# A change to a kernel

A Trainium2 kernel in Tile. Each change is traced through the code before it is run; then its result is given, and at the end why.

## The inputs

From the reference program:

~~~python
D_MODEL = 1024
BATCH = 1
SEQ = 1024
DEPTH = 2
D_MIX = 2 * D_MODEL
W_POOL = D_MIX // 4
W_FFT = D_MIX // 4
W_SSD = D_MIX // 4
W_ATTN = D_MIX - W_POOL - W_FFT - W_SSD
POOL_WINDOWS = (2, 4, 8, 16)
POOL_GC = W_POOL // len(POOL_WINDOWS)
SSD_HEAD_DIM = 64
SSD_HEADS = W_SSD // SSD_HEAD_DIM
SSD_GROUPS = 2
SSD_STATE = 128
CONV_K = 4
CONV_LEFT = 2
CONV_CH = W_SSD + 2 * SSD_GROUPS * SSD_STATE
CHUNK = 128
HEAD_DIM = 64
N_Q_HEADS = W_ATTN // HEAD_DIM
N_KV_HEADS = 2
Q_PER_KV = N_Q_HEADS // N_KV_HEADS
KV_W = N_KV_HEADS * HEAD_DIM
ROPE_AXIS_DIM = HEAD_DIM // 2
ROPE_THETA = 10000.0
GRID_W = 64
BLOCK_Q = CHUNK
N_META = 16
META_PAD = (-N_META) % CHUNK
NORM_EPS = 1e-6
SPLIT_SIZES = (W_POOL, W_POOL, W_FFT, W_FFT, CONV_CH, W_SSD, 2 * SSD_HEADS, W_ATTN, KV_W, KV_W, W_ATTN)
IN_COLS = sum(SPLIT_SIZES)
kernel_name = "hybrid_pool_fourier_ssd_gqa_encoder"
_drawn_inputs = setup_inputs
def setup_inputs(seed: int = 0) -> dict:
    key = jax.random.key(seed)
    ks = jax.random.split(key, 16)
    f32 = jnp.float32
    nrm = lambda k, shape, s: jax.random.normal(k, shape, f32) * s
    x = nrm(ks[0], (BATCH, SEQ, D_MODEL), 1.0)
    meta_tokens = nrm(ks[1], (N_META, D_MODEL), 1.0)
    norm_w = 1.0 + nrm(ks[2], (DEPTH, D_MODEL), 0.02)
    w_in = nrm(ks[3], (DEPTH, D_MODEL, IN_COLS), D_MODEL ** -0.5)
    w_out = nrm(ks[4], (DEPTH, D_MIX, D_MODEL), D_MIX ** -0.5)
    pool_w = nrm(ks[5], (DEPTH, len(POOL_WINDOWS), POOL_GC, POOL_GC), POOL_GC ** -0.5)
    pool_scale = 1.0 + nrm(ks[6], (DEPTH, W_POOL), 0.02)
    fourier_w = nrm(ks[7], (DEPTH, W_FFT, W_FFT), W_FFT ** -0.5)
    conv_w = nrm(ks[8], (DEPTH, CONV_K, CONV_CH), CONV_K ** -0.5)
    conv_b = nrm(ks[9], (DEPTH, CONV_CH), 0.02)
    dt0 = jnp.exp(jax.random.uniform(ks[10], (DEPTH, 2, SSD_HEADS), f32, np.log(1e-3), np.log(1e-1)))
    dt_bias = dt0 + jnp.log(-jnp.expm1(-dt0))
    a_log = jnp.log(jax.random.uniform(ks[11], (DEPTH, 2, SSD_HEADS), f32, 1.0, 16.0))
    d_skip = 1.0 + nrm(ks[12], (DEPTH, SSD_HEADS), 0.1)
    ssd_norm_w = 1.0 + nrm(ks[13], (DEPTH, W_SSD), 0.02)
    q_norm_w = 1.0 + nrm(ks[14], (DEPTH, HEAD_DIM), 0.02)
    k_norm_w = 1.0 + nrm(ks[15], (DEPTH, HEAD_DIM), 0.02)
    return {"x": x, "meta_tokens": meta_tokens, "norm_w": norm_w, "w_in": w_in, "w_out": w_out,
            "pool_w": pool_w, "pool_scale": pool_scale, "fourier_w": fourier_w,
            "conv_w": conv_w, "conv_b": conv_b, "dt_bias": dt_bias, "a_log": a_log,
            "d_skip": d_skip, "ssd_norm_w": ssd_norm_w, "q_norm_w": q_norm_w, "k_norm_w": k_norm_w}
def setup_inputs(seed=0):
    import zlib
    import numpy as np
    out = dict(_drawn_inputs(seed))
    spreads = {}
    factors = {'pool_scale': 8.0, 'conv_b': 2.744, 'ssd_norm_w': 4.53, 'q_norm_w': 8.0, 'k_norm_w': 8.0}
    for name, (base, spread) in spreads.items():
        noise = np.random.default_rng([zlib.crc32(name.encode()), seed]).standard_normal(out[name].shape)
        drawn = base * np.exp(spread * noise) if base else spread * noise
        out[name] = __import__('jax').numpy.asarray(drawn.astype(out[name].dtype))
    for name, factor in factors.items():
        out[name] = (out[name] * factor).astype(out[name].dtype)
    return out
~~~

## The kernel

This version passes the check below. Parts that the changes do not touch are left out, as marked.

~~~python
from contextlib import ExitStack
from itertools import islice
import numpy as np
import concourse.bass as bass
import concourse.tile as tile
from concourse import mybir
from concourse._compat import with_exitstack
F32 = mybir.dt.float32
F32R = mybir.dt.float32r
AF = mybir.ActivationFunctionType
ALU = mybir.AluOpType
AX = mybir.AxisListType
PSUM = bass.MemoryType.PSUM
# ... lines 14 to 16 left out
NM = 16
L = NM + SEQ
DEPTH = 2
EPS = 1e-6
CH = [(0, 348), (348, 346), (694, 346)]
SLOT = 1056
QC = 104
NQ = L // QC
# ... lines 25 to 28 left out
T_UP, T_GP, T_FA, T_FB, T_GF, T_XBC, T_Z, T_Q, T_K, T_V, T_GA = 0, 4, 8, 10, 12, 16, 24, 28, 32, 33, 34
NT = 38
V_NW, V_PS, V_CW, V_CB, V_SN, V_DS, V_QN, V_KN, V_DTB, V_AL = 0, 8, 12, 44, 52, 56, 60, 61, 62, 63
# ... lines 32 to 36 left out
def hybrid_trunk(ctx: ExitStack, tc: tile.TileContext, io, out, depth=DEPTH, taps=None):
    nc = tc.nc
    taps = taps or {}
    def tap(name, ap, idx=None):
        if name in taps:
            nc.sync.dma_start(taps[name] if idx is None else taps[name][idx], ap)
    const = ctx.enter_context(tc.tile_pool(name="const", bufs=1))
    bigp = ctx.enter_context(tc.tile_pool(name="bigp", bufs=1))
    wp = ctx.enter_context(tc.tile_pool(name="wp", bufs=2))
    smp = ctx.enter_context(tc.tile_pool(name="smp", bufs=2))
    psp = ctx.enter_context(tc.tile_pool(name="psp", bufs=2, space=PSUM))
    drp = ctx.enter_context(tc.tile_pool(name="drp", bufs=1, space=DRAM))
    ct = const.tile([128, NC], F32, name="ct")
    nc.sync.dma_start(ct, io["consts"])
    vecs = const.tile([128, DEPTH * NV], F32, name="vecs")
    nc.sync.dma_start(vecs, io["vecs"])
    ident = ct[:, C_ID:C_ID + 128]
    blk = ct[:, C_BLK:C_BLK + 128]
    ones = const.tile([128, 128], F32, name="ones")
    nc.vector.memset(ones, 1.0)
    epst = const.tile([128, 1], F32, name="epst")
    nc.vector.memset(epst, EPS)
    NBIG = 33
    uid = [0]
    def nm(s):
        uid[0] += 1
# ... lines 63 to 69 stand in the diff
    def ps(tag):
        return psp.tile([128, 512], F32, name=nm("ps"), tag=tag, bufs=PSB[tag])
    def f(ap):
        return ap.bitcast(F32)
    def split(hi, lo, src):
        nc.scalar.copy(hi, src)
        nc.vector.tensor_tensor(lo, src, f(hi), op=ALU.subtract)
    def mm3(out_ps, ah, al, bh, bl, start, stop):
        nc.tensor.matmul(out_ps, ah, bh, start=start, stop=False)
        nc.tensor.matmul(out_ps, ah, bl, start=False, stop=False)
        nc.tensor.matmul(out_ps, al, bh, start=False, stop=stop)
    def rstd(ssum, cw, n, tag="n"):
        lt = sm(tag)
        nc.scalar.activation(lt[:, :cw], ssum, AF.Ln, bias=epst, scale=1.0 / n)
        y = sm(tag)
        nc.scalar.activation(y[:, :cw], lt[:, :cw], AF.Exp, scale=-0.5)
        u = sm(tag)
        nc.scalar.activation(u[:, :cw], y[:, :cw], AF.Square)
        nc.vector.scalar_tensor_tensor(u[:, :cw], ssum, n * EPS, u[:, :cw], op0=ALU.add, op1=ALU.mult)
        nc.vector.tensor_scalar(u[:, :cw], u[:, :cw], -0.5 / n, 1.5, op0=ALU.mult, op1=ALU.add)
        nc.vector.tensor_tensor(y[:, :cw], y[:, :cw], u[:, :cw], op=ALU.mult)
# ... lines 91 to 93 left out
    def vec(l, col, n=1):
        return vecs[:, l * NV + col:l * NV + col + n]
    def prenorm(l, h):
        hh = [big(F32R) for _ in range(8)]
        hl = [big(F32R) for _ in range(8)]
        for c0, cw in CH:
            ss = ps("xx")
            for d in range(8):
                sq = sm()
                nc.scalar.activation(sq[:, :cw], h[d][:, c0:c0 + cw], AF.Square)
                nc.tensor.matmul(ss[:, :cw], ones, sq[:, :cw], start=(d == 0), stop=(d == 7))
            rs = rstd(ss[:, :cw], cw, D)
            for d in range(8):
                t = sm()
                nc.vector.scalar_tensor_tensor(t[:, :cw], h[d][:, c0:c0 + cw], vec(l, V_NW + d), rs[:, :cw], op0=ALU.mult, op1=ALU.mult)
                split(hh[d][:, c0:c0 + cw], hl[d][:, c0:c0 + cw], t[:, :cw])
        return hh, hl
    def wsplit(raw, kk, cols=128):
        wh = wp.tile([128, 8, 128], F32R, name=nm("wh"), tag="wh", bufs=2)
        wl = wp.tile([128, 8, 128], F32R, name=nm("wl"), tag="wl", bufs=2)
        split(wh[:, :kk, :cols], wl[:, :kk, :cols], raw)
        return wh, wl
    def wraw(src, kk, cols=128):
        w = wp.tile([128, 8, 128], F32, name=nm("wr"), tag="wr", bufs=2)
        nc.sync.dma_start(w[:, :kk, :cols], src)
        return w[:, :kk, :cols]
    def proj(s, w, evac, cols=128):
        wh, wl = w
        for ci, (c0, cw) in enumerate(CH):
            p = ps("mm")
            for k in range(8):
                mm3(p[:cols, :cw], wh[:, k, :cols], wl[:, k, :cols], s.hh[k][:, c0:c0 + cw], s.hl[k][:, c0:c0 + cw], k == 0, k == 7)
            evac(ci, c0, cw, p[:cols, :cw])
            yield
    def win(l, t):
        return wsplit(wraw(io["w1"][l, t], 8), 8)
    def proj_copy(s, w, off=0):
        t = big()
        yield from proj(s, w, lambda ci, c0, cw, p: nc.scalar.copy(t[:, off + c0:off + c0 + cw], p))
        return t
    def spill(l, s, t0, n, key):
        dst = drp.tile([n, 128, L], F32, name=nm("gd"))
        s.gd[key] = dst
        for i in range(n):
            def evac(ci, c0, cw, p):
                t = sm("s")
                nc.scalar.copy(t[:, :cw], p)
                nc.sync.dma_start(dst[i, :, c0:c0 + cw], t[:, :cw])
            yield from proj(s, win(l, t0 + i), evac)
            yield
    def gate(s, key, i):
        g = big()
        nc.sync.dma_start(g[:, :L], s.gd[key][i])
# ... lines 147 to 176 stand in the diff
        nc.vector.memset(u[:, 0:8], 0.0)
        nc.vector.memset(u[:, 8 + L:16 + L], 0.0)
        yield from proj(s, win(l, T_UP + g), lambda ci, c0, cw, p: nc.scalar.copy(u[:, 8 + c0:8 + c0 + cw], p))
        yield
        gt = gate(s, "p", g)
        yield
        pw = sm()[:, :128]
        nc.sync.dma_start(pw, io["pool_w"][l, g])
        pws = sm(dt=F32R)
        pwh, pwl = pws[:, :128], pws[:, 128:256]
        split(pwh, pwl, pw)
        cur, m = u, 1
        while m < w:
            nxt = big()
            if m == 1:
                a, b = 1, 0
                lo, n = 1, L + 15
            else:
                a, b = m // 2, -(m // 2)
# ... lines 196 to 202 stand in the diff
        if e1:
            nc.vector.tensor_tensor(cur[:, 8 + L - e1:8 + L], cur[:, 8 + L - e1:8 + L], rc[:, 12:12 + e1], op=ALU.mult)
        o = big()
# ... lines 206 to 214 stand in the diff
    def fft_tables(l, s):
        cc = big()
        nc.sync.dma_start(cc[:, :1026], io["cc"])
        t = [big() for _ in range(4)]
        cN = t[2][0:1, 512:512 + 257]
        nc.sync.dma_start(cN, io["cn"])
# ... lines 221 to 223 left out
        nc.sync.dma_start(a[0], io["fw"][l, 0])
        nc.sync.dma_start(a[1], io["fw"][l, 1])
        nc.sync.dma_start(t[2][1:128, 0:512], io["fw"][l, 2, 1:128])
        nc.sync.dma_start(a[3], io["fw"][l, 3])
        nc.sync.dma_start(wn, io["fw"][l, 2, 0:1])
# ... lines 229 to 235 left out
            p = ps("xx")
# ... lines 237 to 242 left out
        for c in range(2):
            p = ps("xx")
# ... lines 245 to 247 left out
            split(o[:, 0:512], o[:, 512:1024], p)
            s.m2.append(o)
        p = ps("xx")
        for m in range(2):
            nc.tensor.matmul(p[0:1, :], cc[:, m * 257 + 256:m * 257 + 257], we[m], start=(m == 0), stop=False)
        nc.tensor.matmul(p[0:1, :], cN[:, 256:257], wn, start=False, stop=True)
        s.mn = big(F32R)[0:1, :1024]
        split(s.mn[:, 0:512], s.mn[:, 512:1024], p[0:1, :])
        yield
    def fft_proj(l, s):
        s.fe, s.fo = [], []
        for i in range(2):
            a = wraw(io["w1"][l, T_FA + i], 8)
            b = wraw(io["w1"][l, T_FB + i], 8)
            e_, o_ = big(), big()
            e = e_[:, :1024].rearrange("p (k c) -> p k c", c=128)
            o = o_[:, :1024].rearrange("p (k c) -> p k c", c=128)
            nc.vector.tensor_tensor(e, a, b, op=ALU.add)
            nc.vector.tensor_tensor(o, a, b, op=ALU.subtract)
            if i == 0:
                nc.vector.tensor_copy(e[:, :, 0:1], a[:, :, 0:1])
                nc.vector.tensor_copy(o[:, :, 0:1], b[:, :, 0:1])
            for kind, w in ((0, e), (1, o)):
                u = yield from proj_copy(s, wsplit(w, 8))
                fo = big()
                if kind == 0:
                    nc.vector.tensor_copy(fo[:, 0:HALF + 1], u[:, 0:HALF + 1])
                    nc.vector.tensor_tensor(fo[:, 1:HALF], u[:, 1:HALF], u[:, HALF + 1:L][:, ::-1], op=ALU.add)
                else:
                    nc.vector.memset(fo[:, 0:1], 0.0)
                    nc.vector.tensor_tensor(fo[:, 1:HALF], u[:, 1:HALF], u[:, HALF + 1:L][:, ::-1], op=ALU.subtract)
                    if i == 0:
                        y = big()[0:1, 0:HALF + 1]
                        nc.vector.tensor_copy(y, u[0:1, 0:HALF + 1])
                        nc.vector.tensor_tensor(y[:, 1:HALF], u[0:1, 1:HALF], u[0:1, HALF + 1:L][:, ::-1], op=ALU.add)
                        ny = big(F32R)
                        s.nyh, s.nyl = ny[0:1, 0:HALF + 1], ny[0:1, 528:528 + HALF + 1]
                        split(s.nyh, s.nyl, y)
                n = HALF + 1 - kind
                r = big(F32R)
                split(r[:, 0:n], r[:, 528:528 + n], fo[:, 0:n])
                (s.fe, s.fo)[kind].append(r)
                yield
    def fft_inner(l, s):
        s.uc, s.us = [], []
        for n in range(5):
            n0 = n * 128
            for kind in range(2):
                nn = min(128, HALF + 1 - kind - n0)
                src, m = ((s.fe, s.m1), (s.fo, s.m2))[kind]
                p = ps("xx")
# ... lines 299 to 306 left out
    def fft_outer(l, s):
        y = [big() for _ in range(4)]
        for ki, (k0, kw) in enumerate(KCH):
# ... lines 310 to 314 left out
            for d in range(4):
                pa, pb = ps("xx"), ps("xx")
# ... lines 317 to 330 left out
        s.fy = y
# ... lines 332 to 335 left out
    def qk_chunk(l, s, wcol, c0, cw, p):
        raw = sm("q")
# ... lines 338 to 340 left out
        ss = ps("xx")
# ... lines 342 to 353 left out
    def att_kv(l, s):
        s.k1 = [big(F32R) for _ in range(2)]
        s.k3 = [big(F32R) for _ in range(2)]
        for v in range(2):
            nc.vector.memset(f(s.k3[v])[64:65, :L], 1.0)
        def evac(ci, c0, cw, p):
            r = qk_chunk(l, s, V_KN, c0, cw, p)
            cs = slice(c0, c0 + cw)
            for v in range(2):
                src = r[64 * v:64 * v + 64, :cw]
                nc.scalar.copy(s.k1[v][0:64, cs], src)
                nc.scalar.copy(s.k1[v][64:128, cs], src)
                nc.vector.tensor_tensor(s.k3[v][0:64, cs], src, f(s.k1[v])[64 * v:64 * v + 64, cs], op=ALU.subtract)
        yield from proj(s, win(l, T_K), evac)
        yield
        vt = yield from proj_copy(s, win(l, T_V))
        s.vt = [big(F32R)[:, :1024].rearrange("p (k v c) -> p k v c", v=2, c=128) for _ in range(2)]
        s.vt.append(wp.tile([128, 1, 2, 128], F32R, name=nm("vt"), tag="vt", bufs=1))
        for k0 in range(0, KT, 4):
            kn = min(4, KT - k0)
            rows = 128 if k0 < 8 else L - 1024
            p = ps("xx")
            for k in range(kn):
                nc.tensor.transpose(p[:rows, k * 128:k * 128 + 128], vt[:, (k0 + k) * 128:(k0 + k) * 128 + rows], ident)
            pv = p[:rows, :kn * 128].rearrange("p (k v c) -> p k v c", v=2, c=64)
            for v in range(2):
                hi = s.vt[k0 // 4][:rows, 0:kn, v, 0:64]
                lo = s.vt[k0 // 4][:rows, 0:kn, v, 64:128]
                split(hi, lo, pv[:, :, v])
        yield
    def att_q(l, s, t):
        s1 = [big(F32R) for _ in range(2)]
        def evac(ci, c0, cw, p):
            r = qk_chunk(l, s, V_QN, c0, cw, p)
            cs = slice(c0, c0 + cw)
            for e in range(2):
                src = r[64 * e:64 * e + 64, :cw]
                hi = s1[e][64 * e:64 * e + 64, cs]
                nc.scalar.copy(hi, src)
                nc.vector.tensor_tensor(s1[e][64 - 64 * e:128 - 64 * e, cs], src, f(hi), op=ALU.subtract)
        yield from proj(s, win(l, T_Q + t), evac)
        s.s1[t] = s1
        yield
    def att_max(l, s, t):
        s1, k1 = s.s1[t], s.k1[t // 2]
        mx = wp.tile([128, KT, 2, 3], F32, name=nm("mx"), tag="mx", bufs=2)
        nc.vector.memset(mx[:, KT - 1], 0.0)
        s.q2[t] = [big(F32R) for _ in range(2)]
        for e in range(2):
            nc.gpsimd.dma_start(s.q2[t][e][0:64, :L], s1[e][64 * e:64 * e + 64, :L])
        for e in range(2):
            for q in range(KT):
                qn = min(128, L - q * 128)
                for ci, (c0, cw) in enumerate(CH):
                    p = ps("sc")
                    nc.tensor.matmul(p[:qn, :cw], s1[e][:, q * 128:q * 128 + qn], k1[:, c0:c0 + cw], start=True, stop=True)
                    nc.vector.tensor_reduce(mx[:qn, q, e, ci:ci + 1], p[:qn, :cw], axis=AX.X, op=ALU.max)
                yield
        mneg = wp.tile([128, KT, 33], F32, name=nm("mneg"), tag="mneg", bufs=2)
        nc.vector.memset(mneg, 0.0)
        for e in range(2):
            nc.vector.tensor_reduce(mneg[:, :, 32 * e], mx[:, :, e], axis=AX.X, op=ALU.max, negate=True)
        for q0 in range(0, KT, 4):
            p = ps("xx")
            n = 0
            for q in range(q0, min(q0 + 4, KT)):
                qn = min(128, L - q * 128)
                nc.tensor.transpose(p[:33, n:n + qn], mneg[:qn, q, :], ident[:qn, :qn])
                n += qn
            for e in range(2):
                nc.scalar.copy(s.q2[t][e][64:65, q0 * 128:q0 * 128 + n], p[32 * e:32 * e + 1, :n])
        yield
    def att_main(l, s, t):
# ... lines 427 to 429 left out
        for c0, cw in CH:
            cs = slice(c0, c0 + cw)
            sums = None
            for e in range(2):
                r = slice(64 * e, 64 * e + 64)
                pv = ps("pv")
                acc = wp.tile([128, 348], F32, name=nm("acc"), tag="acc", bufs=2)
                first = None
                for k in range(KT):
                    kn = min(128, L - k * 128)
                    kr = slice(k * 128, k * 128 + kn)
                    p = ps("sc")
                    nc.tensor.matmul(p[:kn, :cw], k1[:, kr], s1[e][:, cs], start=True, stop=False)
                    nc.tensor.matmul(p[:kn, :cw], k3[0:65, kr], q2[e][0:65, cs], start=False, stop=True)
                    pf = wp.tile([128, 348], F32, name=nm("pf"), tag="pf", bufs=3)
# ... lines 445 to 447 left out
                    nc.vector.tensor_copy(ph[:kn, :cw], pf[:kn, :cw])
                    nc.vector.tensor_tensor(pl[:kn, :cw], pf[:kn, :cw], f(ph)[:kn, :cw], op=ALU.subtract)
                    nc.tensor.matmul(pv[:, :cw], s.vt[k // 4][:kn, k % 4, v, :], ph[:kn, :cw], start=(k == 0), stop=False)
                    nc.tensor.matmul(pv[:, :cw], s.vt[k // 4][:kn, k % 4, v, :], pl[:kn, :cw], start=False, stop=(k == KT - 1))
                    if k == 0:
                        first = pf
                    elif k == 1:
                        nc.gpsimd.tensor_tensor(acc[:, :cw], first[:, :cw], pf[:, :cw], op=ALU.add)
                    else:
                        nc.gpsimd.tensor_tensor(acc[:kn, :cw], acc[:kn, :cw], pf[:kn, :cw], op=ALU.add)
                    yield
                if sums is None:
                    sums = ps("xx")
                nc.tensor.matmul(sums[r, :cw], ones[:, :64], acc[:, :cw], start=True, stop=True)
                top = sm("a")
# ... lines 463 to 471 stand in the diff
        yield
    def ssd_dt(l, s):
        raw = wp.tile([128, 8, 128], F32, name=nm("wr"), tag="wr", bufs=2)
        nc.sync.dma_start(raw[:, :, :40], io["wdt"][l])
        x = big()
        yield from proj(s, wsplit(raw[:, :, :40], 8, 40),
             lambda ci, c0, cw, p: nc.scalar.activation(x[:40, c0:c0 + cw], p, AF.Identity, bias=vec(l, V_DTB)[:40]), cols=40)
        e, u, dt = big(), big(), big()
        R = slice(0, 40)
        nc.scalar.activation(e[R, :L], x[R, :L], AF.Abs)
        nc.scalar.activation(e[R, :L], e[R, :L], AF.Exp, scale=-1.0)
        nc.vector.tensor_scalar(u[R, :L], e[R, :L], 1.0, None, op0=ALU.add)
        nc.vector.scalar_tensor_tensor(e[R, :L], u[R, :L], 1.0, e[R, :L], op0=ALU.subtract, op1=ALU.subtract)
        nc.scalar.activation(u[R, :L], u[R, :L], AF.Ln)
        nc.vector.tensor_tensor(u[R, :L], u[R, :L], e[R, :L], op=ALU.subtract)
        nc.vector.scalar_tensor_tensor(dt[R, :L], x[R, :L], 0.0, u[R, :L], op0=ALU.max, op1=ALU.add)
        a = wp.tile([40, 1], F32, name=nm("a"), tag="a", bufs=1)
        nc.scalar.activation(a, vec(l, V_AL)[R], AF.Exp)
        nc.vector.tensor_scalar(a, a, -1.0, None, op0=ALU.mult)
        da = big()
        nc.vector.tensor_scalar(da[R, :L], dt[R, :L], a, None, op0=ALU.mult)
# ... lines 493 to 495 left out
        t1 = big()
# ... lines 497 to 499 left out
        cs = t1[R, :L].rearrange("p (q t) -> p q t", t=QC)
# ... lines 501 to 504 left out
        nc.vector.tensor_tensor(e3, ce.unsqueeze(2).broadcast_to([40, NQ, QC]), cs, op=ALU.subtract)
        nc.scalar.activation(e[R, :L], e[R, :L], AF.Exp)
        nc.vector.tensor_tensor(t1[64:104, :L], e[R, :L], dt[R, :L], op=ALU.mult)
        ecs = u
        nc.scalar.activation(ecs[R, :L], t1[R, :L], AF.Exp)
        dec = wp.tile([40, NQ], F32, name=nm("dec"), tag="dec", bufs=1)
        nc.scalar.activation(dec, ce, AF.Exp)
        csd = drp.tile([NQ, 2, 8, QC], F32, name=nm("csd"))
        ecd = drp.tile([NQ, 2, 8, QC], F32, name=nm("ecd"))
        ded = drp.tile([2, 8, NQ], F32, name=nm("ded"))
        for i, r in ((0, slice(0, 8)), (1, slice(32, 40))):
            nc.sync.dma_start(csd[:, i].rearrange("q r t -> r q t"), t1[r, :L].rearrange("p (q t) -> p q t", t=QC))
            nc.sync.dma_start(ecd[:, i].rearrange("q r t -> r q t"), ecs[r, :L].rearrange("p (q t) -> p q t", t=QC))
            nc.sync.dma_start(ded[i], dec[r])
        s.csd, s.ecd = csd, ecd
# ... lines 520 to 525 stand in the diff
                base = q
            o = (q - base) * 144
            nc.tensor.transpose(p[:QC, o:o + 104], t1[:104, q * QC:(q + 1) * QC], ident[:104, :104])
            nc.tensor.transpose(p[:QC, o + 104:o + 144], dt[:40, q * QC:(q + 1) * QC], ident[:40, :40])
            if q % 3 == 2 or q == NQ - 1:
# ... lines 531 to 535 left out
                s.tok += [t[:QC, o + 144 * i:o + 144 * i + 144] for i in range(n)]
        yield
    def ssd_conv(l, s, t):
        x = big()
        nc.vector.memset(x[:, 0:2], 0.0)
# ... lines 541 to 547 stand in the diff
        yield
    def ssd_tok(s, q):
        qs = slice(q * QC, (q + 1) * QC)
        px = ps("sc")
        for j in range(4):
            nc.tensor.transpose(px[:QC, j * 128:j * 128 + 128], s.xbc[j][:, qs], ident)
# ... lines 554 to 572 stand in the diff
            d = s.decb[:, i, :, q].rearrange("p (a j) -> p j a", j=4)
            for a in range(2):
# ... lines 575 to 609 stand in the diff
            px, bt = ssd_tok(s, q)
            xx = big()
            xt, xw = xx[:QC, :512], xx[:QC, 512:1024]
            nc.scalar.copy(xt, px[:QC])
# ... lines 614 to 659 stand in the diff
            s.z.append(gate(s, "z", j))
        yield
    def ssd_fin(l, s):
        for c0, cw in CH:
# ... lines 664 to 670 stand in the diff
                nc.tensor.matmul(ss[:, :cw], ones, sq[:, :cw], start=(j == 0), stop=(j == 3))
# ... lines 672 to 678 stand in the diff
        for g in gens:
            for _ in g:
                pass
    def weave(*streams):
        st = [[iter(g), n, 0] for g, n in streams]
        while st:
            x = min(st, key=lambda x: (x[2] + 0.5) / x[1])
            x[2] += 1
            if next(x[0], StopIteration) is StopIteration:
                st.remove(x)
            else:
                yield
# ... lines 691 to 723 stand in the diff
        run(fft_outer(l, s), mark="fft outer")
        run(fft_mix(l, s), mark="fft mix")
# ... lines 726 to 745 stand in the diff
    return b.astype(np.uint32).view(np.float32)
def _constants():
    f32 = np.float32
# ... lines 749 to 760 left out
    sc = 1.0 / np.sqrt(float(L) * 512.0)
# ... lines 762 to 769 left out
    dl = np.zeros((2, 5, 128, 1048), f32)
# ... lines 771 to 778 left out
    rows = np.repeat(np.arange(16, dtype=f32), 64)
    cols = np.tile(np.arange(64, dtype=f32), 16)
    z = np.zeros(NM, f32)
    rows, cols = np.concatenate([z, rows]), np.concatenate([z, cols])
# ... lines 783 to 790 left out
def _layout(i):
# ... lines 792 to 795 left out
    cols = [np.arange(s0, s0 + 128) for s0 in starts]
# ... lines 797 to 801 left out
    cols = np.concatenate(cols)
    w1 = w_in[:, :, cols].reshape(DEPTH, 8, 128, NT, 128).transpose(0, 3, 2, 1, 4)
    perm = np.array([0, 2, 4, 6, 1, 3, 5, 7])
    r40 = np.concatenate([perm] * 4 + [8 + perm])
    wdt = w_in[:, :, o_dt + r40].reshape(DEPTH, 8, 128, 40).transpose(0, 2, 1, 3)
    w2 = a["w_out"].reshape(DEPTH, 4, 4, 128, 8, 128).transpose(0, 1, 4, 3, 2, 5)
    fw = a["fourier_w"]
    rows = np.concatenate([np.arange(256), [256], np.arange(511, 384, -1), np.arange(384, 256, -1)])
# ... lines 810 to 817 left out
    xT = np.concatenate([a["meta_tokens"], a["x"][0]], 0).T
# ... lines 819 to 821 left out
def kernel(**inputs):
# ... lines 823 to 826 left out
    io = {k: nc.dram_tensor(k, v.shape, mybir.dt.from_np(v.dtype), kind="ExternalInput").ap() for k, v in arrays.items()}
# ... lines 828 to 832 left out
~~~

## The check

Each version is built for the chip and then run in the instruction-level simulator with its race detector on. The run must end, and the outputs must be finite and agree with the reference within bounds. A version can fail by a data race, a semaphore race, a deadlock, NaN or inf, wrong values, a read of memory that it has not written, or a refusal by the build. The simulator fills memory that was never written with NaN and refuses most reads of bytes that still belong to an earlier tile. Tile gives a tile its slot at its first write; tiles of one tag take their slots in the order in which the code first writes them, while other ready work may be reordered; a deadlock over slots is found when the kernel is built.

## Change 1, to the kernel above

~~~diff
--- before.py
+++ after.py
@@ -63,7 +63,7 @@
         return f"{s}{uid[0]}"
     def big(dt=F32):
         return bigp.tile([128, SLOT], dt, name=nm("big"), tag="big", bufs=NBIG)
-    SMB = {"n": 5, "q": 5, "s": 2, "a": 3, "c": 2}
+    SMB = {"n": 5, "q": 5, "s": 3, "a": 3, "c": 2}
     def sm(tag="n", dt=F32):
         return smp.tile([128, 348], dt, name=nm("sm"), tag="sm" + tag, bufs=SMB[tag])
     PSB = {"mm": 2, "sc": 3, "pv": 1, "xx": 2}
@@ -147,30 +147,35 @@
         return silu_(g)
     def silu_(t):
         nc.scalar.activation(t[:, :L], t[:, :L], AF.Silu)
+        tc.keep_in_program_order(nc.scalar.preload_act_table_set("natural_log_exp_and_others"))
         return t
     def outproj(l, g, mixed, src, dst, keep=None):
         mh = [big(F32R) for _ in range(4)]
         ml = [big(F32R) for _ in range(4)]
-        for k in range(4):
+        for c0, cw in CH:
+            for k in range(4):
+                split(mh[k][:, c0:c0 + cw], ml[k][:, c0:c0 + cw], mixed[k][:, c0:c0 + cw])
+        for d in range(8):
+            rows = slice(d * 128, d * 128 + 128)
+            wh, wl = wsplit(wraw(io["w2"][l, g, d], 4), 4)
+            if keep is not None and src is not None:
+                nc.sync.dma_start(keep[d][:, :L], src[rows])
             for c0, cw in CH:
-                split(mh[k][:, c0:c0 + cw], ml[k][:, c0:c0 + cw], mixed[k][:, c0:c0 + cw])
-        yield
-        for d in range(8):
-            if keep is not None:
-                ht = keep[d]
-            else:
-                ht = big()
-            if src is not None:
-                nc.sync.dma_start(ht[:, :L], src(d))
-            wh, wl = wsplit(wraw(io["w2"][l, g, d], 4), 4)
-            for c0, cw in CH:
+                if keep is None:
+                    ht = sm("s")[:, :cw]
+                    nc.sync.dma_start(ht, src[rows, c0:c0 + cw])
+                else:
+                    ht = keep[d][:, c0:c0 + cw]
                 p = ps("mm")
                 for k in range(4):
                     mm3(p[:, :cw], wh[:, k], wl[:, k], mh[k][:, c0:c0 + cw], ml[k][:, c0:c0 + cw], k == 0, k == 3)
-                nc.vector.tensor_tensor(ht[:, c0:c0 + cw], ht[:, c0:c0 + cw], p[:, :cw], op=ALU.add)
-            if dst is not None:
-                nc.sync.dma_start(dst(d), ht[:, dst.c0:L] if hasattr(dst, "c0") else ht[:, :L])
-            yield
+                nc.vector.tensor_tensor(ht, ht, p[:, :cw], op=ALU.add)
+                if dst is not None and keep is None:
+                    nc.sync.dma_start(dst[rows, c0:c0 + cw], ht)
+                yield
+            if dst is not None and keep is not None:
+                skip = L - dst.shape[1]
+                nc.sync.dma_start(dst[rows], keep[d][:, skip:L])
     def pool_group(l, s, g):
         w = WINDOWS[g]
         u = big()
@@ -196,7 +201,6 @@
                 lo, n = m, L + 16 - 2 * m
             nc.gpsimd.tensor_tensor(nxt[:, lo:lo + n], cur[:, lo - (1 if m == 1 else m // 2):lo - (1 if m == 1 else m // 2) + n], cur[:, lo + (0 if m == 1 else m // 2):lo + (0 if m == 1 else m // 2) + n], op=ALU.add)
             cur, m = nxt, 2 * m
-        dh, dl = big(F32R), big(F32R)
         rc = ct[:, C_RC + 24 * g:C_RC + 24 * g + 24]
         e0, e1 = w // 2, w // 2 - 1
         nc.vector.tensor_tensor(cur[:, 8:8 + e0], cur[:, 8:8 + e0], rc[:, 0:e0], op=ALU.mult)
@@ -206,9 +210,10 @@
         for c0, cw in CH:
             d = sm()
             nc.vector.scalar_tensor_tensor(d[:, :cw], cur[:, 8 + c0:8 + c0 + cw], 1.0 / w, u[:, 8 + c0:8 + c0 + cw], op0=ALU.mult, op1=ALU.subtract)
-            split(dh[:, c0:c0 + cw], dl[:, c0:c0 + cw], d[:, :cw])
+            dh, dl = sm(dt=F32R), sm(dt=F32R)
+            split(dh[:, :cw], dl[:, :cw], d[:, :cw])
             p = ps("xx")
-            mm3(p[:, :cw], pwh, pwl, dh[:, c0:c0 + cw], dl[:, c0:c0 + cw], True, True)
+            mm3(p[:, :cw], pwh, pwl, dh[:, :cw], dl[:, :cw], True, True)
             nc.vector.scalar_tensor_tensor(o[:, c0:c0 + cw], p[:, :cw], vec(l, V_PS + g), gt[:, c0:c0 + cw], op0=ALU.mult, op1=ALU.mult)
         s.mix[g] = o
         yield
@@ -463,9 +468,12 @@
                 nc.scalar.copy(top[r, :cw], pv[0:64, :cw])
                 nc.vector.tensor_tensor(o[r, cs], top[r, :cw], pv[64:128, :cw], op=ALU.add)
                 yield
-            ri = sm("a")
-            nc.vector.reciprocal(ri[:, :cw], sums[:, :cw])
-            nc.vector.tensor_tensor(o[:, cs], o[:, cs], ri[:, :cw], op=ALU.mult)
+            ri, rn = sm("a"), sm("a")
+            nc.scalar.activation(ri[:, :cw], sums[:, :cw], AF.Ln)
+            nc.scalar.activation(ri[:, :cw], ri[:, :cw], AF.Exp, scale=-1.0)
+            nc.vector.tensor_tensor(rn[:, :cw], ri[:, :cw], sums[:, :cw], op=ALU.mult)
+            nc.vector.scalar_tensor_tensor(ri[:, :cw], rn[:, :cw], 2.0, ri[:, :cw], op0=ALU.subtract, op1=ALU.mult)
+            nc.vector.scalar_tensor_tensor(o[:, cs], ri[:, :cw], -1.0, o[:, cs], op0=ALU.mult, op1=ALU.mult)
         g = silu_((yield from proj_copy(s, win(l, T_GA + t))))
         nc.vector.tensor_tensor(o[:, :L], o[:, :L], g[:, :L], op=ALU.mult)
         s.mix[12 + t] = o
@@ -520,6 +528,7 @@
         s.decb = wp.tile([128, 2, 8, NQ], F32, name=nm("decb"), tag="decb", bufs=1)
         nc.sync.dma_start(s.decb, ded.rearrange("a r q -> (a r q)").partition_broadcast(128))
         s.tok = []
+        nc.vector.tensor_scalar(t1[0:40, :L], t1[0:40, :L], -1.0, None, op0=ALU.mult)
         for q in range(NQ):
             if q % 3 == 0:
                 p = ps("xx")
@@ -541,7 +550,7 @@
         nc.vector.memset(x[:, 2 + L:4 + L], 0.0)
         yield from proj(s, win(l, T_XBC + t), lambda ci, c0, cw, p: nc.scalar.copy(x[:, 2 + c0:2 + c0 + cw], p))
         y = big()
-        nc.vector.tensor_scalar(y[:, :L], x[:, 0:L], vec(l, V_CW + t), vec(l, V_CB + t), op0=ALU.mult, op1=ALU.add)
+        nc.scalar.activation(y[:, :L], x[:, 0:L], AF.Identity, bias=vec(l, V_CB + t), scale=vec(l, V_CW + t))
         for j in range(1, 4):
             nc.vector.scalar_tensor_tensor(y[:, :L], x[:, j:j + L], vec(l, V_CW + 8 * j + t), y[:, :L], op0=ALU.mult, op1=ALU.add)
         s.xbc[t] = silu_(y)
@@ -554,19 +563,18 @@
         pb = ps("xx")
         for g in range(2):
             nc.tensor.transpose(pb[:QC, g * 128:g * 128 + 128], s.xbc[4 + g][:, qs], ident)
-        bt = sm()[:QC, :256]
+        bt = sm("q")[:QC, :256]
         nc.scalar.copy(bt, pb[:QC, :256])
         return px, bt
     def hv(ap):
         return ap.rearrange("p (j a c) -> p j a c", a=2, c=64)
-    def ssd_state(s, i, q, px, bt, st, xw):
+    def ssd_state(s, i, q, x, bt, st, xw, new):
         w = s.tok[q][:, 64 + 32 * i:72 + 32 * i].rearrange("p (a j) -> p j a", j=4)
         for a in range(2):
-            nc.vector.tensor_tensor(hv(xw)[:, :, a], hv(px[:QC])[:, :, a], w[:, :, a].unsqueeze(2).broadcast_to([QC, 4, 64]), op=ALU.mult)
+            nc.vector.tensor_tensor(hv(xw)[:, :, a], hv(x[:QC])[:, :, a], w[:, :, a].unsqueeze(2).broadcast_to([QC, 4, 64]), op=ALU.mult)
         p = ps("pv")
         for g in range(2):
             nc.tensor.matmul(p[:, g * 256:g * 256 + 256], bt[:, g * 128:g * 128 + 128], xw[:, g * 256:g * 256 + 256], start=True, stop=True)
-        new = s.st[i][:, 512 * (q % 2):512 * (q % 2) + 512]
         if st is None:
             nc.scalar.copy(new, p)
         else:
@@ -575,35 +583,29 @@
                 nc.gpsimd.tensor_tensor(hv(new)[:, :, a], hv(st)[:, :, a], d[:, :, a].unsqueeze(2).broadcast_to([128, 4, 64]), op=ALU.mult)
             nc.vector.tensor_tensor(new, new, p, op=ALU.add)
         return new
-    def ssd_off(s, i, q, st, tag, e):
+    def ssd_off(s, q, st, tag):
         qs = slice(q * QC, (q + 1) * QC)
         p = ps(tag)
         for j in range(4):
             nc.tensor.matmul(p[:, j * QC:(j + 1) * QC], st[:, j * 128:j * 128 + 128], s.xbc[6 + j // 2][:, qs], start=True, stop=True)
-        e = e[:, :4 * QC].rearrange("p (j t) -> p j t", t=QC)
-        for a in range(2):
-            nc.sync.dma_start(e[64 * a:64 * a + 64], s.ecd[q, i, 4 * a:4 * a + 4].partition_broadcast(64))
-        return p[:, :4 * QC].rearrange("p (j t) -> p j t", t=QC), e
+        return p[:, :4 * QC]
     def ssd_bwd(l, s):
-        s.y = [big() for _ in range(4)]
-        s.st = [big(), big()]
+        s.sb = {}
         st = None
-        for q in range(NQ - 1, -1, -1):
-            qs = slice(q * QC, (q + 1) * QC)
-            if st is None:
-                for j in range(4):
-                    nc.gpsimd.memset(s.y[j][:, qs], 0.0)
-            else:
-                p, e = ssd_off(s, 1, q, st, "xx", big())
-                for j in range(4):
-                    nc.vector.tensor_tensor(s.y[j][:, qs], p[:, j], e[:, j], op=ALU.mult)
-            if q > 0:
-                px, bt = ssd_tok(s, q)
-                st = ssd_state(s, 1, q, px, bt, st, big()[:QC, :512])
+        for q in range(NQ - 1, 0, -1):
+            px, bt = ssd_tok(s, q)
+            xw = big()[:QC, :512]
+            if q % 2:
+                t = big()
+            st = ssd_state(s, 1, q, px, bt, st, xw, t[:, 512 * (q % 2):512 * (q % 2) + 512])
+            s.sb[q - 1] = st
             yield
     def ssd_fwd(l, s):
         st = None
+        sf = big()
+        s.y = [s.xbc[j] for j in range(4)]
         mf, mb = ct[:QC, C_MF:C_MF + QC], ct[:QC, C_MB:C_MB + QC]
+        vr = lambda t: t[:, :8 * QC].rearrange("p (r t) -> p r t", t=QC)
         for q in range(NQ):
             qs = slice(q * QC, (q + 1) * QC)
             tok = s.tok[q]
@@ -614,46 +616,45 @@
             pc = ps("xx")
             for g in range(2):
                 nc.tensor.matmul(pc[:QC, g * QC:(g + 1) * QC], s.xbc[4 + g][:, qs], s.xbc[6 + g][:, qs], start=True, stop=True)
-            cf = sm()[:QC, :2 * QC].rearrange("p (g t) -> p g t", t=QC)
-            cb = sm()[:QC, :2 * QC].rearrange("p (g t) -> p g t", t=QC)
+            cf = sm("q")[:QC, :2 * QC].rearrange("p (g t) -> p g t", t=QC)
+            cb = sm("q")[:QC, :2 * QC].rearrange("p (g t) -> p g t", t=QC)
             pcv = pc[:QC, :2 * QC].rearrange("p (g t) -> p g t", t=QC)
             nc.vector.tensor_tensor(cf, pcv, mf.unsqueeze(1).broadcast_to([QC, 2, QC]), op=ALU.mult)
             nc.vector.tensor_tensor(cb, pcv, mb.unsqueeze(1).broadcast_to([QC, 2, QC]), op=ALU.mult)
-            rf, rb = big(), big()
-            vr = lambda t: t[:QC, :8 * QC].rearrange("p (r t) -> p r t", t=QC)
-            nc.sync.dma_start(vr(rf), s.csd[q, 0].partition_broadcast(QC))
-            nc.sync.dma_start(vr(rb), s.csd[q, 1].partition_broadcast(QC))
-            rf, rb = vr(rf), vr(rb)
-            ee = vr(big())
-            gg = vr(big())
+            rf, rb = vr(big()[:QC]), vr(big()[:QC])
+            nc.sync.dma_start(rf, s.csd[q, 0].partition_broadcast(QC))
+            nc.sync.dma_start(rb, s.csd[q, 1].partition_broadcast(QC))
+            e = vr(big())
+            for a in range(2):
+                nc.sync.dma_start(e[64 * a:64 * a + 64].rearrange("p (i j) t -> p i j t", i=2), s.ecd[q, :, 4 * a:4 * a + 4].partition_broadcast(64))
             for r in range(8):
-                nc.vector.tensor_scalar(rb[:, r], rb[:, r], tok[:, 32 + r:33 + r], None, op0=ALU.subtract)
-                nc.vector.scalar_tensor_tensor(ee[:, r], rf[:, r], tok[:, r:r + 1], rb[:, r], op0=ALU.subtract, op1=ALU.min)
-            nc.scalar.activation(ee, ee, AF.Exp)
+                nc.scalar.activation(rb[:, r], rb[:, r], AF.Identity, bias=tok[:, 32 + r:33 + r])
+                nc.vector.scalar_tensor_tensor(rf[:, r], rf[:, r], tok[:, r:r + 1], rb[:, r], op0=ALU.add, op1=ALU.min)
+            nc.scalar.activation(rf, rf, AF.Exp)
             for r in range(8):
                 g = (r % 4) // 2
-                nc.vector.tensor_scalar(gg[:, r], cb[:, g], tok[:, 136 + r:137 + r], None, op0=ALU.mult)
-                nc.vector.scalar_tensor_tensor(gg[:, r], cf[:, g], tok[:, 104 + r:105 + r], gg[:, r], op0=ALU.mult, op1=ALU.add)
-            nc.gpsimd.tensor_tensor(gg, gg, ee, op=ALU.mult)
+                nc.scalar.activation(rb[:, r], cb[:, g], AF.Copy, scale=tok[:, 136 + r:137 + r])
+                nc.vector.scalar_tensor_tensor(rb[:, r], cf[:, g], tok[:, 104 + r:105 + r], rb[:, r], op0=ALU.mult, op1=ALU.add)
+            nc.gpsimd.tensor_tensor(rb, rb, rf, op=ALU.mult)
+            if q > 0:
+                pf = ssd_off(s, q, st, "pv")
+                nc.vector.tensor_tensor(e[:, 0:4], pf.rearrange("p (j t) -> p j t", t=QC), e[:, 0:4], op=ALU.mult)
+            if q < NQ - 1:
+                pb = ssd_off(s, q, s.sb[q], "sc")
+                nc.vector.tensor_tensor(e[:, 4:8], pb.rearrange("p (j t) -> p j t", t=QC), e[:, 4:8], op=ALU.mult)
+            if 0 < q < NQ - 1:
+                nc.gpsimd.tensor_tensor(e[:, 0:4], e[:, 0:4], e[:, 4:8], op=ALU.add)
+            y = e[:, 4:8] if q == 0 else e[:, 0:4]
             pd = ps("xx")
             for r in range(8):
                 a, j = r // 4, r % 4
                 h = 2 * j + a
-                nc.tensor.matmul(pd[64 * a:64 * a + 64, j * QC:(j + 1) * QC], xt[:, h * 64:h * 64 + 64], gg[:, r], start=True, stop=True)
-            pdv = pd[:, :4 * QC].rearrange("p (j t) -> p j t", t=QC)
-            if st is not None:
-                eb = big()
-                p, e = ssd_off(s, 0, q, st, "pv", eb)
-                tmp = eb[:, 512:512 + 4 * QC].rearrange("p (j t) -> p j t", t=QC)
-                nc.vector.tensor_tensor(tmp, p, e, op=ALU.mult)
-                nc.vector.tensor_tensor(tmp, tmp, pdv, op=ALU.add)
-                for j in range(4):
-                    nc.gpsimd.tensor_tensor(s.y[j][:, qs], s.y[j][:, qs], tmp[:, j], op=ALU.add)
-            else:
-                for j in range(4):
-                    nc.vector.tensor_tensor(s.y[j][:, qs], s.y[j][:, qs], pdv[:, j], op=ALU.add)
+                nc.tensor.matmul(pd[64 * a:64 * a + 64, j * QC:(j + 1) * QC], xt[:, h * 64:h * 64 + 64], rb[:, r], start=True, stop=True)
+            nc.vector.tensor_tensor(y, y, pd[:, :4 * QC].rearrange("p (j t) -> p j t", t=QC), op=ALU.add)
+            for j in range(4):
+                nc.vector.scalar_tensor_tensor(s.y[j][:, qs], s.xbc[j][:, qs], vec(l, V_DS + j), y[:, j], op0=ALU.mult, op1=ALU.add)
             if q < NQ - 1:
-                st = ssd_state(s, 0, q, xt, bt, st, xw)
+                st = ssd_state(s, 0, q, xt, bt, st, xw, sf[:, 512 * (q % 2):512 * (q % 2) + 512])
             yield
     def ssd_z(l, s):
         for j in range(4):
@@ -664,7 +665,6 @@
             cs = slice(c0, c0 + cw)
             ss = ps("xx")
             for j in range(4):
-                nc.vector.scalar_tensor_tensor(s.y[j][:, cs], s.xbc[j][:, cs], vec(l, V_DS + j), s.y[j][:, cs], op0=ALU.mult, op1=ALU.add)
                 nc.vector.tensor_tensor(s.y[j][:, cs], s.y[j][:, cs], s.z[j][:, cs], op=ALU.mult)
                 sq = sm()
                 nc.scalar.activation(sq[:, :cw], s.y[j][:, cs], AF.Square)
@@ -672,7 +672,7 @@
             rs = rstd(ss[:, :cw], cw, 512)
             for j in range(4):
                 nc.vector.scalar_tensor_tensor(s.y[j][:, cs], s.y[j][:, cs], vec(l, V_SN + j), rs[:, :cw], op0=ALU.mult, op1=ALU.mult)
-        yield
+            yield
     def run(*gens, mark=None):
         if MARKS is not None and mark:
             MARKS.append((mark, len(nc.cur_bb.bb.instructions)))
@@ -691,33 +691,30 @@
     def chain(*gens):
         for g in gens:
             yield from g
-    def dsrc(t):
-        return lambda d: t[d * 128:(d + 1) * 128, :]
+    nc.scalar.preload_act_table_set("natural_log_exp_and_others")
     h = [big() for _ in range(8)]
     for d in range(8):
         nc.sync.dma_start(h[d][:, :L], io["xT"][d * 128:(d + 1) * 128, :])
-    hsrc = dsrc(io["xT"])
+    hsrc = io["xT"]
     for l in range(depth):
         s = S()
         s.mix, s.s1, s.q2, s.xbc, s.z, s.gd = {}, {}, {}, {}, [], {}
         s.hh, s.hl = prenorm(l, h)
         for d in range(8):
             tap(f"hn{l}", f(s.hh[d])[:, :L], d)
-        run(att_kv(l, s), att_q(l, s, 0), att_max(l, s, 0), mark="kvq")
         fill = chain(spill(l, s, T_GP, 4, "p"), spill(l, s, T_GF, 4, "f"), spill(l, s, T_Z, 4, "z"))
+        run(weave((chain(att_kv(l, s), att_q(l, s, 0), att_max(l, s, 0)), 28), (islice(fill, 9), 9)), mark="kvq")
         for t in range(4):
             side = [att_q(l, s, t + 1), att_max(l, s, t + 1)] if t < 3 else []
-            run(weave((att_main(l, s, t), 64), (chain(*side), 24), (islice(fill, 12), 12)), mark=f"att{t}")
+            run(weave((att_main(l, s, t), 64), (chain(*side), 24), (islice(fill, 7), 7)), mark=f"att{t}")
         d0 = drp.tile([D, L], F32, name=nm("hd"))
         d1 = drp.tile([D, L], F32, name=nm("hd"))
         for t in range(4):
             tap(f"mix{l}", s.mix[12 + t][:, :L], 12 + t)
-        run(outproj(l, 3, [s.mix[12 + t] for t in range(4)], hsrc, dsrc(d0)), mark="out att")
-        run(*[pool_group(l, s, g) for g in range(4)], mark="pool")
+        run(weave((outproj(l, 3, [s.mix[12 + t] for t in range(4)], hsrc, d0), 24), (chain(*[pool_group(l, s, g) for g in range(4)]), 20), (fill, 1)), mark="out att, pool")
         for t in range(4):
             tap(f"mix{l}", s.mix[t][:, :L], t)
-        run(outproj(l, 0, [s.mix[t] for t in range(4)], dsrc(d0), dsrc(d1)), mark="out pool")
-        run(fft_proj(l, s), mark="fft proj")
+        run(weave((outproj(l, 0, [s.mix[t] for t in range(4)], d0, d1), 24), (fft_proj(l, s), 16)), mark="out pool, fft proj")
         run(ssd_dt(l, s), mark="dt")
         run(*[ssd_conv(l, s, t) for t in range(8)], mark="conv")
         run(fft_tables(l, s), fft_inner(l, s), mark="fft inner")
@@ -726,20 +723,17 @@
         for t in range(4):
             tap(f"mix{l}", s.fy[t][:, :L], 4 + t)
         run(ssd_bwd(l, s), mark="bwd")
-        run(ssd_fwd(l, s), mark="fwd")
         h = [big() for _ in range(8)]
-        run(outproj(l, 1, s.fy, dsrc(d1), None, h), mark="out fft")
+        run(weave((ssd_fwd(l, s), 10), (outproj(l, 1, s.fy, d1, None, h), 24)), mark="fwd, out fft")
         run(ssd_z(l, s), ssd_fin(l, s), mark="fin")
         for t in range(4):
             tap(f"mix{l}", s.y[t][:, :L], 8 + t)
         if l < depth - 1:
             d2 = drp.tile([D, L], F32, name=nm("hd"))
-            hsrc = dsrc(d2)
-            run(outproj(l, 2, s.y, None, hsrc, h), mark="outproj(l, 2, s.y, None, hsrc, h))")
+            hsrc = d2
+            run(outproj(l, 2, s.y, None, d2, h), mark="out ssd")
         else:
-            fin = dsrc(out)
-            fin.c0 = NM
-            run(outproj(l, 2, s.y, None, fin, h), mark="outproj(l, 2, s.y, None, fin, h))")
+            run(outproj(l, 2, s.y, None, out, h), mark="out ssd")
 def _rnd12(x):
     b = np.ascontiguousarray(x, np.float32).view(np.uint32).astype(np.uint64)
     b = (b + 0x7FF + ((b >> 12) & 1)) & 0xFFFFF000
~~~

### Trace

1. Hunks in order.
- `SMB["s"]` goes 2 to 3. `silu_` gains a table preload.
- `outproj` loses its early yield, yields once per chunk (8 × 3 = 24), and uses `sm("s")` or `keep`. It holds `wh`/`wl`, `mh`/`ml` and PSUM tag `mm`.
- `pool_group` moves `dh`, `dl` to `sm`.
- `att_main` replaces the reciprocal by Ln, Exp and one Newton step.
- `ssd_dt` negates `t1[0:40]`. `ssd_conv` moves its first tap to the scalar engine.
- `ssd_tok`, `ssd_state`, `ssd_off`, `ssd_bwd`, `ssd_fwd` are reworked: backward states go in `s.sb`, and `s.y` aliases `s.xbc`.
- `ssd_fin` loses the skip term and yields inside its loop.
- The driver weaves kvq, attention, outproj with pool and the rest of `fill`, outproj with fft_proj, and ssd_fwd with outproj.

2. Tag "s". `outproj` holds one `ht` for one chunk: load, add, store, then yield. `spill` also finishes its tile before yielding. Three slots cover both.

3. `outproj` with `keep`. `keep[d][:, :L]` is loaded before its chunks. For group 2, `src` is None and h was already filled. For `out`, `skip` is L minus its width, the 16 that `fin.c0 = NM` gave before, if `out` is 1024 wide; its declaration is not printed.

4. Pool. Per group the tag "n" sees `pw`, `pws`, then `d`, `dh`, `dl` per chunk. `pws` lives through the chunks, giving 4 live against 5. No yield falls inside that loop. This closes.

5. Attention reciprocal. With r = exp(-ln s), `rn` = r·s, then `ri` = (rn−2)·r, then o = −ri·o = r(2−rs)·o. The sign is right and the Newton step repairs the table error. Each vector instruction has at most one PSUM input. Tag "a" needs `ri` and `rn` at once, out of 3.

6. SSD signs. `t1[0:40]` is negated after `csd` and `ecs` are written from it, and before the transposes. Then `rb + tok` and `rf + tok` equal the old subtractions. Columns 64 and up come from `t1[64:104]`, which is untouched. `ce` is defined in lines left out, but its printed uses come before the negation.

7. States. For q=9, `t` is allocated and half 1 written. For q=8, half 0 of the same tile is written with `st` in half 1. For q=7 there is a new tile, and at q=1 the fifth. `s.sb[q-1]` holds for 0..8, and the forward pass reads `s.sb[q]` only when q<9. In the forward pass `sf` alternates halves, and the previous half is read before it is overwritten at q+2.

8. `y` selection. At q=0, `e[:, 4:8]` is backward only. At q=5 the halves are summed. At q=9, `e[:, 0:4]` is forward only. The skip is added once, as its line left `ssd_fin`. Does the alias lose x? `ssd_tok` reads `s.xbc[j][:, qs]` earlier in the same trip, and later trips touch other columns. The backward pass has finished.

9. `big` slots in the last weave. Taking the two token tiles as `big` (their line is left out), at q=0 there are xbc 8, tokens 2, states 5, mh/ml 8, h 1, trip tiles 4 and sf 1, which is 29. At q=5: 8+2+2+8+5+4+1 = 30. At q=9: 8+1+0+8+8+4+1 = 30. The limit is 33. The fft_proj weave has hh/hl 16, mh/ml 8, fe/fo/ny 4, and u, fo, r 3, which is also 31. Neither blocks.

10. PSUM in the forward pass. `pf` takes "pv", is read, and then `ssd_state` takes "pv". `px` and the backward offset use "sc". `pb`, `pc`, `pd` take "xx" in turn. There is no cycle.

11. Weight slots under weaving. `wsplit` gives `wh` and `wl` with `bufs=2`, and each is held across the three yields of `proj` or of one `d` in `outproj`. How many streams hold one at once? In kvq the main chain and `fill` make 2. In the attention weave, `att_q` runs early (keys .02 to .15) and the T_GA projection late (keys from 60.5/64 = .945), so with `fill` there are 2. The fft_proj weave has 2. The weave of `outproj`, the pool chain and `fill` may have 3.

12. Is `fill` finished by then? Each spill tile yields 3 times in `proj` and once after, so 4. Three spills of 4 tiles make 48. The old code took 4 × 12 = 48. The new code takes 9 + 4 × 7 = 37. Since 37 = 9 × 4 + 1, tile 9 of the chain (the second of "z") has done `win` and chunk 0 and stands at its first yield. Its matmuls for chunks 1 and 2 are still to come and read its `wh`, `wl`. Call this pair F.

13. The weave then picks by `(x[2] + 0.5) / x[1]`: outproj .0208, pool .025, outproj .0625, pool .075, and fill only at .5, then 1.5.
- outproj trip 0 splits the mix, takes the second `wh` (A), and writes its first "mm" tile (A0).
- pool trip 0 calls `win(l, T_UP + g)`, taking a third `wh` (B), then "mm" tile B0.
- outproj trip 1 writes "mm" tile A1 from A.

14. Can B get a slot? It needs F or A to be released. F is released only after fill's chunks 1 and 2, whose "mm" tiles come at keys .5 and 1.5, far behind B0. A is released only after A1 and A2.

15. Could the scheduler run A1 before B0, since its operands are ready? A1 first-writes a tile of tag "mm", and B0 precedes it in the code. Tiles of one tag are first written in code order, so A1 follows B0. B0's matmul reads B, B waits for A, and A waits for A1. The F route is likewise behind B0. The two "mm" buffers do not help, because it is the order that binds. The cycle is closed for layer 0 on every schedule, and `wl` shows the same cycle.

16. Remaining places. In fft_proj, `wr` holds a and b with no yield between load and use, so 2 fit. `AF.Copy` with a pointer scale and the preload call rest on builder behaviour; the Trainium skill (ScalarE: Activation LUTs) does allow a per-partition pointer scale for ACTIVATE. The four-dimensional `ecd` load names matching shapes [64, 2, 4, 104].

17. Weighing. The arithmetic of the rewrite holds, and the `big` and PSUM counts fit. The certain fault is three live `wh`/`wl` pairs on two slots, with the "mm" order shutting both ways out. The forecast is a slot deadlock found at build, before any value is computed. The doubt left is whether the builder truly keeps the "mm" order across streams.

Verdict before the run: it deadlocks (chance of passing: 12 in 100).

### Result

The version deadlocked.

~~~text
DeadlockException: Deadlock detected!
Tile a4385_19859 (needed by I-19860, InstActivation from kernel.py::497) is waiting for a slot of tag 'a' of pool 'wp' (bufs=1); all of that tag's slots are held by a1950_8290.
Tile sm2545_11991 (needed by I-11993, InstDMACopy from kernel.py::353) is waiting for a slot of tag 'smc' of pool 'smp' (bufs=2); all of that tag's slots are held by sm2535_11935, sm2536_11936.
Tile mx3142_14389 (needed by I-14390, InstMemset from kernel.py::405) is waiting for a slot of tag 'mx' of pool 'wp' (bufs=2); all of that tag's slots are held by mx2615_12433, mx2778_13085.
Tile mneg3403_15259 (needed by I-15260, InstMemset from kernel.py::418) is waiting for a slot of tag 'mneg' of pool 'wp' (bufs=2); all of that tag's slots are held by mneg2686_12725, mneg3037_13927.
Tile wh1629_6116 (needed by I-6118, InstTensorCopy from kernel.py::75) is waiting for a slot of tag 'wh' of pool 'wp' (bufs=2); all of that tag's slots are held by wh1598_5923, wh1623_6090.
Tile wr1648_6293 (needed by I-6294, InstDMACopy from kernel.py::118) is waiting for a slot of tag 'wr' of pool 'wp' (bufs=2); all of that tag's slots are held by wr1628_6114, wr1638_6232.
Tile sm1643_6255 (needed by I-6256, InstDMACopy from kernel.py::166) is waiting for a slot of tag 'sms' of pool 'smp' (bufs=3); all of that tag's slots are held by sm1632_6146, sm1635_6189, sm1641_6238.
If the tiles on a line above must be live at the same time, raise bufs= for their tag or give some of them another tag.
  line 823, in kernel: with tile.TileContext(nc) as tc:
~~~

## Trying a fix

Steps 11 to 15 found this: `wh1629` is pair B, while `wh1598` (F) and `wh1623` (A) hold both slots. `fill` must end during attention, where only two streams hold weights. A third buffer would cost 8 KiB per partition for `wh` and `wl`.

~~~diff
--- before.py
+++ after.py
@@ -707,5 +707,5 @@
         for t in range(4):
             side = [att_q(l, s, t + 1), att_max(l, s, t + 1)] if t < 3 else []
-            run(weave((att_main(l, s, t), 64), (chain(*side), 24), (islice(fill, 7), 7)), mark=f"att{t}")
+            run(weave((att_main(l, s, t), 64), (chain(*side), 24), (islice(fill, 10), 10)), mark=f"att{t}")
         d0 = drp.tile([D, L], F32, name=nm("hd"))
         d1 = drp.tile([D, L], F32, name=nm("hd"))
~~~

Now 9 + 4 × 10 = 49 covers the 48 yields of `fill`, so its entry in the pool weave is empty and only `outproj` and the pool chain hold weights there. Attention still has at most two holders, since `att_q` ends long before the T_GA projection. The `big` counts do not change. The risk is a second fault in the reworked SSD code, which the deadlock kept from running. Chance of passing: 82 in 100.

The patched version passed the check.

The pass confirms that ending `fill` before the outproj and pool weave removes this deadlock, and it clears the forecast's worry about the SSD code for this check; the patched version was not run on a chip. The patch cures the fault for the check without added order. It moves the last 11 `fill` yields into the attention weaves. In the failing version only the first of them, at key .5, fell between trips of `outproj` and the pool chain; the next key, 1.5, comes after both have ended. The patch leaves `(fill, 1)` an empty stream that could go.

## Why change 1 failed

The check's text gives the deciding rule: tiles of one tag are first written in the order in which the code writes them, so an early "mm" tile that cannot start blocks every later one. Before the change, attention took all 48 yields of `fill`, and `outproj` and the pool groups ran in separate calls of `run`, so one stream at a time held weight tiles there.

On a chip. The build stops while the instructions are being ordered, so no program exists and nothing reaches a chip.

The trace in hindsight. Steps 11 to 15 decided it, and they hold. The recount agrees with the yields and the keys. One statement is inexact: step 6 says that columns 64 and up come from `t1[64:104]`, but the second transpose fills columns 104 to 143 from `dt[:40]`. The negation leaves that alone too, so the conclusion of the step holds. Step 17's doubt about "mm" order across streams is likely settled: `sm1632_6146` and `sm1635_6189` stay held, which fits `outproj` chunks 1 and 2 never running, though no "mm" tile is named. That `wl` shares the cycle is not in the message. Step 9 assumed the token tiles' tag from left-out lines, step 3 assumed the width of `out`, and step 16 left `AF.Copy` and the preload to builder behaviour. The patched version keeps all three places and passes.

To carry over. When generators sharing a slot tag are newly interleaved, count the yields each takes to find one left suspended with a live tile. Then count live tiles per tag at every switch, and check whether a second shared tag's write order blocks the holders' release.
